# A change to a kernel

A Trainium2 kernel in raw Bass. Each change is traced through the code before it is run; then its result is given, and at the end why.

## The inputs

From the reference program:

~~~python
D_MODEL = 1024
BATCH = 1
SEQ = 512
DEPTH = 2
GRID_W = 64
CTX_LEN = 256
EPS = 1e-6
F_GROUPS = 4
F_GROUP_DIM = D_MODEL // 16
F_WIDTH = F_GROUPS * F_GROUP_DIM
M_HEADS = 4
M_HEAD_DIM = 3 * D_MODEL // 32
M_WIDTH = M_HEADS * M_HEAD_DIM
M_CHUNK = 64
K_CONV = 5
A_HEADS = 4
A_NOPE = 64
A_ROPE = 32
A_V = 3 * D_MODEL // 32
A_WIDTH = A_HEADS * A_V
Q_LORA = D_MODEL // 4
KV_LORA = D_MODEL // 8
Q_BLOCK = 128
ROPE_THETA = 10000.0
MLP_HIDDEN = 4 * D_MODEL
IN_WIDTHS = (F_WIDTH, M_WIDTH, M_WIDTH, M_WIDTH, M_WIDTH, 4 * M_HEADS, Q_LORA, KV_LORA, A_ROPE)
IN_WIDTH = F_WIDTH + 4 * M_WIDTH + 4 * M_HEADS + Q_LORA + KV_LORA + A_ROPE
MIX_WIDTH = F_WIDTH + M_WIDTH + A_WIDTH
HEAD_DIM = 64
A_Q_HEADS = 8
A_KV_HEADS = 2
B_GROUPS = ((128, 1), (512, 4), (2048, 16))
B_HEADS = 4
N_B = len(B_GROUPS)
D_FF = 4 * D_MODEL
A_Q_W = A_Q_HEADS * HEAD_DIM
A_KV_W = A_KV_HEADS * HEAD_DIM
B_W = B_HEADS * HEAD_DIM
IN_W = sum(IN_SIZES)
_drawn_inputs = setup_inputs
def setup_inputs(seed=0):
    out = dict(first_inputs(seed))
    for name, value in second_inputs(seed + 1).items():
        if name != "x":
            out[name + "_2"] = value
    return out
def setup_inputs(seed=0):
    import zlib
    import numpy as np
    out = dict(_drawn_inputs(seed))
    spreads = {}
    factors = {'g_norm1': 8.0,
     'g_norm2': 4.667,
     'g_mlstm': 8.0,
     'g_q_norm': 8.0,
     'g_kv_norm': 8.0,
     'g_final': 3.007,
     'g_mix_2': 4.308,
     'q_norm_a_2': 8.0,
     'k_norm_a_2': 8.0,
     'q_norm_b_2': 8.0,
     'k_norm_b_2': 8.0}
    for name, (base, spread) in spreads.items():
        noise = np.random.default_rng([zlib.crc32(name.encode()), seed]).standard_normal(out[name].shape)
        drawn = base * np.exp(spread * noise) if base else spread * noise
        out[name] = __import__('jax').numpy.asarray(drawn.astype(out[name].dtype))
    for name, factor in factors.items():
        out[name] = (out[name] * factor).astype(out[name].dtype)
    return out
~~~

## The kernel

This version passes the check below. Parts that the changes do not touch are left out, as marked.

~~~python
from contextlib import ExitStack, contextmanager
import concourse.bass as bass
from concourse import mybir
P = 128
D = 1024
KC = D // P
S = 512
C = 256
T_ALL = S + C
NT = S // P
NTC = T_ALL // P
EPS = 1e-6
MH, MD = 4, 96
NOPE, ROPE, AV = 64, 32, 96
# ... lines 15 to 20 left out
PCOLS = 128
NEG = -1e30
PB, PG1, PG2, PGQ, PGKV, PBI, PBF, PCONV, PGM = 0, 48, 56, 64, 66, 67, 68, 69, 109
PQA, PKA, PQB = 64, 65, 66
MODT = 24
MASK_COLS = 2 * 448 + 2 * P
MOD_FIRST, MOD_RING = 6, 3
MOD_EARLY, MOD_NORM, MOD_FOLD = 14, 4, 6
# ... lines 29 to 45 left out
    def next(self, key, k=1):
        self.count[key] = self.count.get(key, 0) + k
        return self._value(key)
# ... lines 49 to 70 left out
def program(nc, io, per_pass):
    with ExitStack() as ctx:
        def sb(name, shape, dt=F32):
            return ctx.enter_context(nc.sbuf_tensor(name, shape, dt))
        def sem(name):
            return ctx.enter_context(nc.semaphore(name))
# ... lines 77 to 87 left out
        prm = sb("prm", [P, PCOLS])
# ... lines 89 to 101 left out
        def area(off, *shape, parts=P):
            n = 1
            for s in shape:
                n *= s
            assert off + n <= ARENA, (off, shape)
            v = arena[0:parts, off:off + n]
            if len(shape) == 2:
                v = v.rearrange("p (a b) -> p a b", b=shape[1])
            if len(shape) == 3:
                v = v.rearrange("p (a b c) -> p a b c", b=shape[1], c=shape[2])
            return v
# ... lines 113 to 117 left out
        job_dve = sem("job_for_dve")
        pair_free = [sem(f"pair_free{i}") for i in range(4)]
# ... lines 120 to 124 left out
        const_in = {n: sem(f"const_in_{n}") for n in ("start", "fourier", "mla", "gqa", "dilated", "mask", "prm")}
# ... lines 126 to 128 left out
        act_pool = sem("act_pool")
# ... lines 130 to 138 left out
        decay_free = sem("decay_free")
        negm_in = sem("negm_rows_spread")
        negm_out = sem("negm_rows_out")
# ... lines 142 to 147 stand in the diff
        mla_scores = sem("mla_scores_for_max")
        mla_shift = sem("mla_shift_ready")
        mla_by_key = sem("mla_scores_by_key")
# ... lines 151 to 251 left out
        a_kr, a_ks = a_p[0], a_p[1]
        q_hi, q_lo, q_32 = ([v[0:96, h, :] for h in range(MH)] for v in (h_hi, h_lo, H32))
        k_hi, k_lo, k_32 = ([v[0:96, MH + h, :] for h in range(MH)] for v in (h_hi, h_lo, H32))
# ... lines 255 to 261 stand in the diff
        B0 = 2 * P + 2 * S
        g_qh, g_ql = u6_hi[:, 0:4, :], u6_lo[:, 0:4, :]
        g_kh, g_kl = u6_hi[:, 4, :], u6_lo[:, 4, :]
        g_nm, g_sel = u6_hi[:, 5, :], u6_lo[:, 5, 0:P]
        g_va = [area(B0 + i * S, NT, P) for i in range(2)]
        GR0 = B0 + 2 * S
        g_sq = [area(GR0 + i * S, S) for i in range(2)]
        g_qg = [area(GR0 + (2 + i) * S, S) for i in range(2)]
# ... lines 270 to 275 stand in the diff
        g_y = [area(GR0 + (7 + i) * S, S) for i in range(2)]
        d_v = area(B0, 3 * NT, 2, 192)
        d_mask = area(B0 + 3 * NT * 384, MASK_COLS)
        R0 = B0 + 3 * NT * 384 + MASK_COLS
        r_sq = [area(R0 + i * S, S) for i in range(2)]
        r_qg = [area(R0 + (2 + i) * S, S) for i in range(2)]
        r_r = [area(R0 + (4 + i) * S, S) for i in range(2)]
        r_qc = [area(R0 + (6 + i) * S, S) for i in range(2)]
# ... lines 284 to 289 stand in the diff
        d_mx = [mxg[:, 8 * i:8 * i + 8].rearrange("p (a b) -> p a b", b=2) for i in range(3)]
        gate = [area(i * KC * S, KC, S) for i in range(2)]
        mx_f = [area(2 * KC * S + i * S, S) for i in range(4)]
# ... lines 293 to 302 left out
        def bank(b):
            return pp[b // 2][:, (b % 2) * S:(b % 2 + 1) * S]
# ... lines 305 to 327 left out
        def dil_mask(n):
            at, k = ((0, 448), (448, 448), (896, P), (896 + P, P))[n]
            m = d_mask[:, at:at + k].unsqueeze(1)
# ... lines 331 to 364 left out
        def decay_parts(j, d, ctx_q):
            cols, diag = spans(j, d, ctx_q)
# ... lines 367 to 379 left out
        def _(sp):
            t = Tally(sp, "sp", per_pass)
            def mod_tile(ti, slot):
                sp.dma_start(mod_first[slot].rearrange("p a b -> p (a b)"), io["modw"][ti]).then_inc(mod_in[slot], 16)
# ... lines 384 to 390 left out
            for slot in range(2):
                sp.wait_ge(w_lo_done, t.next(w_lo_done))
                sp.dma_start(raw[slot][:], io["wt"][slot]).then_inc(raw_in[slot], 16)
# ... lines 394 to 401 left out
            with t.loop(n_tiles // 2 - 1, "tiles") as i:
                for slot in range(2):
                    sp.wait_ge(w_lo_done, t.next(w_lo_done))
                    sp.dma_start(raw[slot][:], io["wt"][i * 2 + (2 + slot)]).then_inc(raw_in[slot], 16)
            for slot in range(2):
                sp.wait_ge(raw_in[slot], 16 * (n_tiles // 2))
# ... lines 408 to 411 left out
        def _(pe):
# ... lines 413 to 423 left out
            def take_pair(p):
                pe.wait_ge(pair_free[p], t.next(pair_free[p]))
            def pair_read(p):
                pe.wait_ge(pair_free[p], t.now(pair_free[p], 1))
            def tile():
                slot = t.tile % 2
                t.tile += 1
                pe.wait_ge(w_lo_done, t.next("w_pe") + 2)
                return w_hi[slot], w_lo[slot]
# ... lines 433 to 455 left out
            def shift_products(w, p, k):
                for c in range(2):
                    cols = slice(k * 256 + c * P, k * 256 + (c + 1) * P)
# ... lines 459 to 508 left out
            def first_mod():
                pe.wait_ge(dve_pe, t.next(dve_pe))
                rows = (pp[0], pp[1], pp[0], pp[2])
                def folded(f):
                    pe.wait_ge(fold_done, f + 1)
                    for c in range(2):
                        for v in range(2):
                            at = S + (MODT - MOD_FOLD + f) * 4 + c * 2 + v
# ... lines 517 to 530 left out
            def mod_row(ti, slot, out):
                pe.wait_ge(mod_in[slot], t.next(mod_in[slot], 16))
# ... lines 533 to 535 left out
            def turn(g, rows, blocks):
                pe.wait_ge(rows_in, t.next(rows_in))
                for c in range(blocks):
                    at = S + 16 * g + 2 * c
# ... lines 540 to 568 left out
            def first_down(w, n):
# ... lines 570 to 581 left out
                for c in range(2):
                    part(c, (3,)).then_inc(job_dve, 1)
# ... lines 584 to 617 left out
            def fourier(n):
# ... lines 619 to 639 left out
                for c in range(2):
                    cols = [slice(c * 256 + a * P, c * 256 + (a + 1) * P) for a in range(2)]
# ... lines 642 to 648 left out
            def mlstm(n):
# ... lines 650 to 658 left out
                for p, src in ((0, gi), (1, ga)):
# ... lines 660 to 662 left out
                    mm.then_inc(job_dve if p == 0 else job_act, 1)
                pair_read(3)
                for i, p in enumerate((2, 3, 0)):
                    take_pair(p)
                    for a in range(2):
                        for c in range(3):
                            at = 384 * a + P * c
# ... lines 670 to 676 left out
                def turn_output(p):
# ... lines 678 to 682 left out
                    mm.then_inc(job_dve, 1)
                project()
                for h in range(MH):
# ... lines 686 to 702 left out
                    for j in range(NTC):
# ... lines 704 to 707 left out
                        for d in range(2):
                            pe.wait_ge(weighted, t.next(weighted))
                            for lo, hi in spans(j, d, ctx_q)[0]:
                                for at in range(lo, hi, P):
                                    i = at // P
                                    col = i * 97 if i < NT else S + (i - NT) * 97
# ... lines 714 to 725 left out
            def mla(n):
# ... lines 727 to 748 left out
                def keys(i, p):
                    at = 2 * MH * P + i * P
                    plain_job(p, [(pp[p][:, a:b], a_hw[:, at:at + P], a_ckv[:, a:b], True, True)
                                  for a, b in segments(T_ALL)], job_act)
                def values(i, p):
                    at = 2 * MH * P + MH * NOPE
# ... lines 755 to 769 left out
                def by_key(s):
                    h, c = s // NTC, s % NTC
                    take_pair(s % 2)
                    cols = segments(S if c < NT else n)
# ... lines 774 to 822 left out
                take_pair(2)
# ... lines 824 to 832 left out
                def part(c, heads):
                    for h in heads:
                        for i, (a, b) in enumerate(passes(w, U)):
# ... lines 836 to 841 left out
                for c in range(3):
                    take_pair(c)
                    part(c, range(3))
                pe.wait_ge(mla_y, t.next(mla_y))
                for c in range(3):
                    part(c, (3,)).then_inc(job_dve, 1)
                take_pair(3)
                part(3, range(MH)).then_inc(tile_used, 1)
                w = tile()
                for c in range(4):
                    feature_job(w, MH, 96, c * P, P, 512, U, n, c, tile_used if c == 3 else job_dve)
            def bank_product(w, c0, width, slot, signal, k_wait=None):
                take_pair(slot)
                for k in range(KC):
                    if k_wait:
                        k_wait(k)
                    for i, (a, b) in enumerate(passes(w, H)):
# ... lines 859 to 870 stand in the diff
                        take_pair(1)
                    for k in ks:
                        for n, (a, b) in enumerate(passes(w, H)):
                            mm = pe.matmul(bank(1), a[:, k * 256 + P:(k + 1) * 256], b[:, k, 0:S],
                                           start=(k == 0 and n == 0), stop=(k == KC - 1 and n == 2))
                    return mm
                def turned():
                    take_pair(1)
                    for c in range(NT):
                        mm = pe.transpose(bank(1)[:, c * P:(c + 1) * P], g_vt[:, c * P:(c + 1) * P], ident[:])
                    mm.then_inc(job_act, 1)
                def maxima(j, part=range(NT)):
# ... lines 883 to 885 left out
                    for i in part:
                        pe.wait_ge(max_done, t.next(max_done))
                        for n in range(len(halves[0][0])):
                            for kv in range(2):
                                q, k = halves[kv][0][n]
                                mm = pe.matmul(bank(4 + 2 * (i % 2) + kv), q[:, i * P:(i + 1) * P], k,
                                               start=(n == 0), stop=(n == len(halves[0][0]) - 1))
                        mm.then_inc(max_scores, 1)
                def scores(s):
# ... lines 895 to 897 left out
                    for n in range(len(halves[0][0])):
                        for kv in range(2):
                            q, k = halves[kv][0][n]
                            pe.matmul(bank(2 * (s % 2) + kv), k[:, c * P:(c + 1) * P], q, start=(n == 0), stop=False)
                    if s == 0:
                        pe.wait_ge(maxt_sb, t.next(maxt_sb))
                    for kv in range(2):
                        nm, sel = halves[kv][1]
                        mm = pe.matmul(bank(2 * (s % 2) + kv), sel, nm, start=False, stop=True)
                    mm.then_inc(st_ready, 1)
                def outputs(s):
# ... lines 909 to 912 left out
                    for kv in range(2):
                        mm = pe.matmul(bank(4 + 2 * (j % 2) + kv), g_va[kv][:, c, :], g_p[s % 3][:, kv, :],
                                       start=(c == 0), stop=(c == NT - 1))
                    mm.then_inc(st_used, 1)
                take_pair(0)
                take_pair(1)
                raw_first_jobs(tile(), (bank(0), bank(1)), S, False, tail_places(S), 2, (job_dve, tile_used), layer == 2)
# ... lines 920 to 941 stand in the diff
                turned()
                maxima(2, late)
# ... lines 944 to 947 left out
                for i in range(NT):
                    mm = pe.transpose(bank(2)[0:8, i * P:(i + 1) * P], g_mx[:, i, :], ident[:])
# ... lines 950 to 958 left out
            def dilated():
                pe.wait_ge(const_in["dilated"], t.next("dilated", 16))
                def take_unit(b):
                    if b == 0:
                        pe.wait_ge(dl_unit_free, t.next(dl_unit_free))
                    else:
                        take_pair(2)
                        take_pair(3)
                def scores(n, b, by_key):
# ... lines 968 to 973 left out
                    for at, width, c, w in dil_blocks(n):
                        for fixed, window in ((hi[0], hi[1]), (lo[0], hi[1]), (hi[0], lo[1])):
                            for hh in range(2):
                                rows = slice(64 * hh, 64 * hh + 64)
                                mm = pe.matmul(dil_unit(b)[:, hh, at:at + width], dil_block(fixed, n, c)[rows],
# ... lines 979 to 997 left out
                def shifted(n, b):
# ... lines 999 to 1001 left out
                    for at, width, shift in parts:
                        for hh in range(2):
                            rows = slice(64 * hh, 64 * hh + 2)
                            mm = pe.matmul(dil_unit(b)[:, hh, at:at + width],
# ... lines 1006 to 1011 left out
                def outputs(pr, n):
# ... lines 1013 to 1015 left out
                    for i, (at, width, c, w) in enumerate(dil_blocks(n)):
                        for hh in range(2):
# ... lines 1018 to 1020 left out
                            mm = pe.matmul(out, v, d_p[(4 * pr + n) % 3][:, hh, at:at + width],
                                           start=(n == i == 0), stop=(n == 3), skip_group_check=True)
                    mm.then_inc(dl_used, 1)
                def values(w, i):
                    take_pair(i)
                    for a in range(2):
                        tok = slice((2 * i + a) * P, (2 * i + a + 1) * P)
                        for k in range(KC):
                            for n, (x_, w_) in enumerate(passes(H, w)):
                                mm = pe.matmul(bank(i)[:, a * 256:(a + 1) * 256], x_[:, k, tok],
# ... lines 1031 to 1033 left out
                def turned(c):
                    take_pair(c)
                    for r in range(NT):
                        mm = pe.transpose(bank(c)[:, r * P:(r + 1) * P], d_vt[c][:, r * P:(r + 1) * P], ident[:])
                    mm.then_inc(job_act, 1)
                for pr in range(2):
# ... lines 1040 to 1042 left out
                        outputs(0, 3)
                    for i in range(6):
                        if pr + i and i + 1 < 6:
# ... lines 1046 to 1052 stand in the diff
                        pe.wait_ge(st_free, t.now(st_free, 2))
                        maxima(0, 0)
                        maxima(1, 1)
# ... lines 1056 to 1098 left out
            def gates():
# ... lines 1100 to 1106 left out
                for _ in range(4):
                    w = tile()
                    for c in range(2):
# ... lines 1110 to 1116 left out
                        mm.then_inc(tile_used if c else job_dve, 1)
# ... lines 1118 to 1141 left out
        def _(act):
# ... lines 1143 to 1150 left out
            def finish(ins, *signals):
                ins.then_inc(own_act, 1)
                act.wait_ge(own_act, t.next(own_act))
                for s in signals:
                    act.sem_inc(s, 1)
            def split():
                slot = t.tile % 2
                t.tile += 1
                act.wait_ge(raw_in[slot], t.next(raw_in[slot], 16))
                act.wait_ge(tile_used, t.next("split"))
                act.activation(w_hi[slot][:], raw[slot][:], ACT.Copy).then_inc(w_hi_done, 1)
            def job(last=False, ahead=0):
                if last:
                    act.wait_ge(tile_used, t.now("split", 1 - ahead))
                else:
                    act.wait_ge(job_act, t.next(job_act))
            def rsqrt_mean(out, psum, width, p, to=act_dve):
                finish(act.activation(out, psum, ACT.Ln, bias=eps[0:out.shape[0], 0:1], scale=1.0 / width),
                       *([pair_free[p]] if p is not None else []))
                act.activation(out, out, ACT.Exp, scale=-0.5).then_inc(to, 1)
            def exp_table():
                act.preload_act_table_set("natural_log_exp_and_others")
            def load_mod(layer, slots, i, s, slot=None):
                slot = s if slot is None else slot
                act.dma_start(slots[slot].rearrange("p a b -> p (a b)"),
                              io["modw"][i * len(slots) + (layer * MODT + s)]).then_inc(mod_in[slot], 16)
            def first_mod():
                act.dma_start(prm[:], io["prm"][0]).then_inc(const_in["prm"], 16)
# ... lines 1179 to 1181 left out
                act.activation(cact[:], cvec, ACT.Exp, scale=-1.0).then_inc(act_dve, 1)
# ... lines 1183 to 1216 left out
            def raw_square(j, n, p, double=False):
# ... lines 1218 to 1222 left out
                act.activation(n_sq[j % 2][:, 0:n], x[:, j, 0:n], ACT.Square).then_inc(act_pool if j < KC - 1 else last_sq, 1)
# ... lines 1224 to 1227 left out
            def raw_norm(n, which, places, r, ring, first=None, early=None, double=False):
# ... lines 1229 to 1233 left out
                if double:
                    act.activation(n_r[:, 0:S], r[:, 0:S], ACT.Exp, scale=-1.0).then_inc(act_dve, 1)
                    act.activation(first_root, halves(r[:, 0:S]), ACT.Exp, scale=-0.5)
                    act.wait_ge(dve_act, t.next(dve_act))
                    act.activation(n_r[:, 0:S], n_r[:, 0:S], ACT.Ln, bias=eps[:, 0:1], scale=1.0 / D).then_inc(act_dve, 1)
                    act.wait_ge(dve_act, t.next(dve_act))
                act.activation(r[:, 0:n], r[:, 0:n], ACT.Exp, scale=-0.5).then_inc(act_dve, 1)
# ... lines 1241 to 1254 left out
            def norm(n, which):
# ... lines 1256 to 1258 left out
                act.activation(n_r[:, 0:n], n_r[:, 0:n], ACT.Exp, scale=-0.5).then_inc(act_dve, 1)
# ... lines 1260 to 1265 left out
            def mlp(n, layer):
# ... lines 1267 to 1269 left out
                def group(i, last, first=False):
# ... lines 1271 to 1273 left out
                    for half in range(2):
# ... lines 1275 to 1284 left out
                        for c in range(2):
# ... lines 1286 to 1289 left out
                            act.activation(u_hi[:, 2 * half + c, 0:n], m_r[c][:, 0:n], ACT.Square).then_inc(hid_hi, 1)
# ... lines 1291 to 1304 left out
                if layer < 3:
                    act.dma_start(prm[:], io["prm"][layer + 1]).then_inc(const_in["prm"], 16)
# ... lines 1307 to 1429 left out
            def mla(n, layer):
# ... lines 1431 to 1449 left out
                ins.then_inc(act_pool, 1)
# ... lines 1451 to 1492 left out
                for h in range(2):
                    ins = act.activation(a_shift[h][:, 0:n], pp[2][0:MH, 0:n], ACT.Copy, scale=-1.0)
                finish(ins, mla_shift)
                for s in range(MH * NTC):
# ... lines 1497 to 1500 left out
                    act.activation(a_p[s % 3][:, 0:k], pp[s % 2][:, 0:k], ACT.Exp, scale=96 ** -0.5)\
# ... lines 1502 to 1511 left out
                for i in range(2):
                    if i:
                        split()
# ... lines 1515 to 1524 stand in the diff
            def gqa_tables():
                act.dma_start(arena[:, 0:B0], io["brope"][0]).then_inc(const_in["gqa"], 16)
                act.activation(g_sel, ident[:], ACT.Copy)
            def first_rope():
                for i in range(2):
                    act.wait_ge(first_out, t.next(first_out))
# ... lines 1531 to 1542 stand in the diff
                def turned():
                    job()
                    src = bank(1).rearrange("p (a b) -> p a b", b=P)
                    act.activation(g_va[0][:, :, 0:64], src[:, :, 0:64], ACT.Copy)
                    act.activation(g_va[1][:, :, 64:128], src[:, :, 64:128], ACT.Copy).then_inc(pair_free[1], 1)
                rope_root(g_r[0])
                split()
                scaled(2, 0, False)
                rope_root(g_r[1])
                scaled(3, 1, True)
                rope_root(g_r[0])
                split()
                scaled(4, 0, False)
                rope_root(g_r[1])
                rope_root(g_r[0])
# ... lines 1558 to 1560 left out
                act.activation(g_nm[0:8, :], bank(2)[0:8, :], ACT.Copy, scale=-1.0)
                act.activation(g_nm[64:72, :], bank(2)[0:8, :], ACT.Copy, scale=-1.0).then_inc(maxt_sb, 1)
                act.dma_start(arena[:, 0:B0], io["brope"][1]).then_inc(const_in["dilated"], 16)
                def sums(j):
                    act.wait_ge(st_used, t.now("st_base") + 4 * (j + 1) + 3)
                    act.activation(g_sum[0:64, :], bank(4 + 2 * (j % 2))[64:128, :], ACT.Copy)
                    act.activation(g_sum[64:128, :], bank(5 + 2 * (j % 2))[0:64, :], ACT.Copy).then_inc(act_dve, 1)
# ... lines 1568 to 1570 left out
                for s in range(4 * NT):
                    act.wait_ge(st_ready, t.next(st_ready))
                    act.wait_ge(st_used, t.next(st_used))
                    act.activation(g_p[s % 3].rearrange("p a b -> p (a b)"), pp[s % 2][:], ACT.Exp, scale=64 ** -0.5)\
# ... lines 1575 to 1582 left out
                t.next("st_base", 4 * NT)
            def dilated():
                def project(i, ahead=False):
# ... lines 1586 to 1592 stand in the diff
                    job(last=i == 1)
                    for a in range(2):
                        src = bank(i)[:, a * 256:(a + 1) * 256].rearrange("p (r h d) -> p r h d", r=2, h=2)
                        ins = act.activation(placed(0, 2 * i + a, slice(0, 2)), src, ACT.Copy)
                    ins.then_inc(pair_free[i], 1)
                def by_feature(c):
                    job(last=c == 1)
                    act.activation(d_vt[c].rearrange("p (r u) -> p r u", r=NT), residue(bank(c)), ACT.Copy)\
                       .then_inc(pair_free[c], 1)
                def turned(g, c):
                    job()
                    out = d_v[:, 4 * g:4 * g + 4, c, :].rearrange("p r (h d) -> p r h d", h=3)[:, :, 0:3:2, :]
                    act.activation(out, bank(c).rearrange("p (r h d) -> p r h d", r=NT, h=2), ACT.Copy)\
# ... lines 1606 to 1610 left out
                def probs(pr, n, b):
# ... lines 1612 to 1614 left out
                    finish(act.activation(d_p[(4 * pr + n) % 3][:, :, 0:k], dil_unit(b)[:, :, 0:k], ACT.Exp,
                                          scale=64 ** -0.5),
                           dl_probs, *((pair_free[2], pair_free[3]) if b else (dl_unit_free,)))
                def sums():
                    act.wait_ge(dl_used, t.next(dl_used, 4) + 3)
                    act.activation(d_sum[0:64], halves(bank(6)[64:128, :]), ACT.Copy)
                    act.activation(d_sum[64:128], halves(bank(7)[0:64, :]), ACT.Copy).then_inc(act_dve, 1)
# ... lines 1622 to 1723 left out
        def _(dve):
# ... lines 1725 to 1739 left out
            def finish(ins, *signals):
                ins.then_inc(own_dve, 1)
                dve.wait_ge(own_dve, t.next(own_dve))
                for s in signals:
                    dve.sem_inc(s, 1)
            def split():
                slot = t.tile % 2
# ... lines 1747 to 1751 left out
            def job(last=False):
                if last:
                    dve.wait_ge(tile_used, t.now("split", 1))
                else:
                    dve.wait_ge(job_dve, t.next(job_dve))
# ... lines 1757 to 1819 left out
            def first_mod():
# ... lines 1821 to 1843 left out
                dve.wait_ge(const_in["prm"], t.next("prm", 16))
                dve.wait_ge(rows_turned, 3)
                set_half(0, PG1)
            def set_half(which, col, final=False):
                at = 24 * which
# ... lines 1849 to 1861 left out
            def next_half_mod(layer):
                dve.wait_ge(const_in["prm"], t.next("prm", 16))
# ... lines 1864 to 1895 left out
            def first_rope():
# ... lines 1897 to 1899 left out
                for c in range(2):
                    job(last=c == 1)
                    dve.tensor_tensor(late_y[c], bank(c), late_r[:, 0:S], ALU.mult).then_inc(first_out, 1)
# ... lines 1903 to 1980 left out
            def mlstm(n):
# ... lines 1982 to 2062 left out
                for h in range(MH):
# ... lines 2064 to 2080 left out
                    for j in range(NTC):
                        job()
                        dve.wait_ge(pv_done, t.next(pv_done))
                        for d in range(2):
                            cols, _ = spans(j, d, ctx_q)
# ... lines 2086 to 2100 left out
            def mla(n):
# ... lines 2102 to 2194 left out
                for i in range(2):
                    if i:
                        split()
                    for c in range(4):
# ... lines 2199 to 2207 stand in the diff
                finish(dve.tensor_tensor(tm, tm, root, ALU.mult))
                finish(dve.tensor_copy(hi, source))
                finish(dve.tensor_tensor(lo, source, back, ALU.subtract), rope_done)
# ... lines 2211 to 2217 stand in the diff
                        src = pp[2 + i % 2][:].rearrange("p (a b) -> p a b", b=S)
                        dve.tensor_reduce(g_mx[:, i, 2 * j:2 * j + 2], src, AX.X, ALU.max).then_inc(max_done, 1)
                rope(0)
# ... lines 2221 to 2233 left out
                for j in range(4):
# ... lines 2235 to 2239 left out
                    dve.tensor_tensor(y[0:64, :], bank(4 + 2 * (j % 2))[0:64, :], g_sum[0:64, :], ALU.mult)
                    finish(dve.tensor_tensor(y[64:128, :], bank(5 + 2 * (j % 2))[64:128, :], g_sum[64:128, :], ALU.mult),
# ... lines 2242 to 2247 left out
            def dilated():
                def rope(i):
                    g, a = i // 2, i % 2
                    hi, back, lo = (dil_part(t6, th, g, a) for t6, th in ((u6_hi, h_hi), (U632, H32), (u6_lo, h_lo)))
                    source = r_tm
# ... lines 2253 to 2259 stand in the diff
                def freed(b):
                    return (pair_free[2], pair_free[3]) if b else (dl_unit_free,)
                def maxima(n, b):
                    finish(masked(n, b))
                    if n < 2:
                        for at, width, c, _ in dil_blocks(n):
                            ins = dve.tensor_reduce(d_mx[0][:, c, :], dil_unit(b)[:, :, at:at + width], AX.X, ALU.max)
# ... lines 2267 to 2282 left out
                def scaled(pr):
                    heard()
                    finish(dve.reciprocal(d_sum, d_sum))
                    dve.tensor_tensor(d_y[pr][0:64], halves(bank(6)[0:64, :]), d_sum[0:64], ALU.mult)
                    finish(dve.tensor_tensor(d_y[pr][64:128], halves(bank(7)[64:128, :]), d_sum[64:128], ALU.mult),
# ... lines 2288 to 2379 left out
        def _(pool):
# ... lines 2381 to 2389 left out
            def add_squares(n, double=False):
                for j in range(KC - 1):
                    pool.wait_ge(act_pool, t.next(act_pool))
# ... lines 2393 to 2434 left out
            def mla():
# ... lines 2436 to 2438 left out
                pool.wait_ge(act_pool, t.next(act_pool))
                for h in range(MH):
                    pool.wait_ge(own_pool, t.next(own_pool))
                    ins = pool.tensor_tensor(k_lo[h][R], a_kr[R, :], k_32[h][R], ALU.subtract)
# ... lines 2443 to 2449 stand in the diff
            pool.memset(eps[:], EPS)
            barrier()
# ... lines 2452 to 2462 left out
            for layer in range(2, 4):
# ... lines 2464 to 2466 left out
                rope_cos(range(5), g_qg, g_qc)
                pool.wait_ge(const_in["dilated"], t.next("dilated", 16))
                rope_cos(range(2), r_qg, r_qc)
                pool.wait_ge(st_free, t.next(st_free, 4) + 2)
                pool.memset(d_v[:, :, :, 64:128], 1.0)
                rope_cos(range(2, 12), r_qg, r_qc)
# ... lines 2473 to 2477 left out
def _w_tile(w, cols=None, rows=P):
    import numpy as np
    k = w.shape[0] // rows
    t = np.zeros((P, TILE), w.dtype)
    t[:rows, :k * w.shape[1]] = w.reshape(k, rows, -1).transpose(1, 0, 2).reshape(rows, -1)
# ... lines 2483 to 2491 left out
def _weights(a):
    import numpy as np
    tiles = []
    fw, mw = 256, MH * MD
    for l in range(2):
# ... lines 2497 to 2502 left out
        g = np.zeros((D, 100), w.dtype)
# ... lines 2504 to 2506 left out
        tiles.append(_w_tile(np.concatenate([g, w[:, v0:v0 + 128]], 1)))
        tiles.append(_w_tile(w[:, v0 + 128:v0 + 384]))
        qk = [_w_tile(np.concatenate([w[:, b + MD * h:b + MD * (h + 1)] for b in (q0, k0)], 1)) for h in range(MH)]
# ... lines 2510 to 2514 left out
        kr = np.zeros((D, 128), w.dtype)
        kr[:, 64:96] = w[:, kr0:kr0 + 32]
        kr[:, 96:128] = w[:, kr0:kr0 + 32][:, _swap32()]
        tiles.append(_w_tile(np.concatenate([w[:, ckv0:ckv0 + 128], kr], 1)))
# ... lines 2519 to 2521 left out
        oa = o[fw + mw:]
        for c in range(2):
# ... lines 2524 to 2530 stand in the diff
            tiles.append(_w_tile(np.concatenate(pair, 1)))
        for pr in range(2):
            for g in range(3):
                b = 768 + 768 * g + 128 * pr
                tiles.append(_w_tile(np.concatenate([w[:, b:b + 128], w[:, b + 256:b + 384]], 1)))
# ... lines 2536 to 2541 left out
        ba = a["w_branch_a_2"][l].reshape(2, 4, 64, D).transpose(1, 0, 2, 3).reshape(512, D)
        br = np.concatenate([ba, a["w_branch_b_2"][l]], 0)
        for i in range(4):
            tiles.append(_w_tile(br[:, 256 * i:256 * (i + 1)]))
        for i in range(4):
# ... lines 2547 to 2552 stand in the diff
def _angles(dim, pos):
    import numpy as np
    inv = (10000.0 ** (-(np.arange(dim // 2, dtype=np.float32) * np.float32(2.0 / dim)))).astype(np.float32)
    return pos.astype(np.float32)[None, :] * inv[:, None]
def _constants():
    import numpy as np
    f4 = np.float32
    def dft(n):
        k = np.arange(n)
        ang = 2 * np.pi * ((k[:, None] * k[None, :]) % n) / n
        return np.cos(ang), np.sin(ang)
    c64, s64 = dft(FG)
    fb = np.zeros((P, 256))
# ... lines 2566 to 2570 left out
    for n in (S, C):
        c, s = dft(n)
        for m in (c, -s):
            m = m / np.sqrt(n * FG)
            parts.append(m.reshape(n // P, P, n).transpose(1, 0, 2).reshape(P, -1))
    fconst = np.concatenate(parts + [fb], 1).astype(f4)
    row, col = np.arange(S) // 64, np.arange(S) % 64
    a8 = [_angles(16, q) for q in (row, col)]
    mrope = np.zeros((P, 2 * S), f4)
    mrope[64:96, 0:S] = np.concatenate([np.cos(a8[0]), np.cos(a8[0]), np.cos(a8[1]), np.cos(a8[1])])
    mrope[96:128, S:] = np.concatenate([-np.sin(a8[0]), np.sin(a8[0]), -np.sin(a8[1]), np.sin(a8[1])])
    a16 = [_angles(32, q) for q in (row, col)]
    a32 = _angles(64, np.arange(S))
    brope = np.zeros((2, P, B_COLS), f4)
# ... lines 2585 to 2601 stand in the diff
    near = np.where(np.abs(u[:, None] - u[None, :]) <= 64, 0.0, NEG)
    comb = np.where((u[:, None] - u[None, :]) % 4 == 0, 0.0, NEG)
    mask = np.concatenate([band[:, 64:], band, band, band[:, :192], near, comb], 1).astype(f4)
    return dict(fconst=fconst, mrope=mrope, brope=brope, mask=mask, ident=np.eye(P, dtype=f4))
B_COLS = 2 * P + 2 * S
def _pack(a):
    import numpy as np
# ... lines 2609 to 2611 left out
    def cols(v):
        return v.reshape(-1, P).T
    x = np.concatenate([a["x"][0], a["ctx"][0]], 0)
    out["xt"] = np.ascontiguousarray(x.T.reshape(KC, P, T_ALL).transpose(1, 0, 2).reshape(P, -1))
    out["gfin"] = np.ascontiguousarray(cols(a["g_final"]))
    prm = np.zeros((4, P, PCOLS), f4)
    cv = np.zeros((4, P, KC, 2), f4)
    modw = np.zeros((4 * MODT, P, KC * 256), f4)
    headw = np.zeros((2, P, HEADW), f4)
    for l in range(4):
# ... lines 2622 to 2626 left out
        prm[l, :, PB:PB + 48] = cols(b[i])
        prm[l, :, PG1:PG1 + 8] = cols(g1[i])
        prm[l, :, PG2 if first else PG2:(PG2) + 8] = cols(g2[i])
        cv[l, :, :, 0], cv[l, :, :, 1] = cols(c0), cols(c1)
        modw[l * MODT:(l + 1) * MODT] = w[i].reshape(KC, P, MODT, 256).transpose(2, 1, 0, 3).reshape(MODT, P, -1)
        if first:
            prm[l, :, PGQ:PGQ + 2] = cols(a["g_q_norm"][i])
            prm[l, :, PGKV] = a["g_kv_norm"][i]
            bg = a["b_gates"][i].reshape(2, 2, MH)
            for d in range(2):
                prm[l, 32 * d:32 * d + MH, PBI] = bg[d, 0]
                prm[l, 32 * d:32 * d + MH, PBF] = bg[d, 1]
            prm[l, 0:MD, PCONV:PCONV + 40] = a["conv_qk"][i].reshape(5, 8, MD).transpose(2, 1, 0).reshape(MD, 40)
            prm[l, 0:MD, PGM:PGM + MH] = a["g_mlstm"][i].reshape(MH, MD).T
            parts, ukv = [], a["w_ukv"][i].reshape(P, MH, NOPE + AV)
            for h in range(MH):
                uq = a["w_uq"][i][:, 96 * h:96 * (h + 1)]
                uq = np.concatenate([uq, uq[:, 64:][:, _swap32()]], 1)
                parts += [uq[0:P], uq[P:]]
# ... lines 2646 to 2653 stand in the diff
    out.update(prm=prm, cv=np.ascontiguousarray(cv.transpose(1, 0, 2, 3).reshape(P, -1)), modw=modw, headw=headw)
    return out
_OUT = (P, KC, S)
# ... lines 2657 to 2661 left out
def kernel(**inputs):
    import numpy as np
    import concourse.bacc as bacc
    from concourse.bass_utils import run_bass_kernel_spmd as run
# ... lines 2666 to 2672 left out
    return np.ascontiguousarray(y.transpose(2, 1, 0).reshape(1, S, D))
~~~

## The check

Each version is built for the chip and then run in the instruction-level simulator with its race detector on. The run must end, and the outputs must be finite and agree with the reference within bounds. A version can fail by a data race, a semaphore race, a deadlock, NaN or inf, wrong values, a read of memory that it has not written, or a refusal by the build. The simulator fills memory that was never written with NaN and refuses most reads of bytes that still belong to an earlier tile.

## Change 1, to the kernel above

~~~diff
--- before.py
+++ after.py
@@ -142,6 +142,8 @@
         weighted = sem("scores_weighted")
         sq_free = sem("square_free")
         rope_done = sem("rope_done")
+        rope_gained = sem("rope_gained")
+        rope_partner = [sem(f"rope_partner_in{i}") for i in range(2)]
         pv_done = sem("pv_done")
         num_free = sem("num_free")
         mla_ready = sem("mla_head_split")
@@ -255,7 +257,6 @@
         a_shift, a_sel = ([v[96:96 + MH, at + h, :] for h in range(MH)] for v, at in ((h_hi, 0), (h_hi, MH)))
         q_ext, k_ext = ([h_hi[0:96 + MH, at + h, :] for h in range(MH)] for at in (0, MH))
         a_mx = mxg[:, 0:NTC * MH].rearrange("p (a b) -> p a b", b=MH)
-        b_perm = area(0, P)
         b_blk = area(P, P)
         b_cos = area(2 * P, S)
         b_sin = area(2 * P + S, S)
@@ -270,6 +271,7 @@
         g_r = [area(GR0 + (4 + i) * S, S) for i in range(2)]
         g_qc = [area(GR0 + (6 + i) * S, S) for i in range(2)]
         g_tm = area(GR0 + 8 * S, S)
+        g_qs = [area(GR0 + 16 * S + i * S, S) for i in range(2)]
         g_vt = area(GR0 + 9 * S, S)
         g_p = [area(GR0 + 2 * i * S, 2, S) for i in range(3)]
         g_sum = area(GR0 + 6 * S, S)
@@ -284,6 +286,7 @@
         r_tm = area(R0 + 8 * S, S)
         d_p = [area(R0 + (9 + 2 * i) * S, 2, S) for i in range(3)]
         d_nat = area(R0 + 15 * S, S)
+        r_qs = [area(R0 + (13 + i) * S, S) for i in range(2)]
         d_vt = r_sq
         d_y = [x[:, 2 * i:2 * i + 2, S:T_ALL] for i in range(2)]
         d_sum, d_res = x[:, 4:6, S:T_ALL], x[:, 6:8, S:T_ALL]
@@ -859,12 +862,10 @@
                         mm = pe.matmul(bank(slot), a[:, k * width + c0:k * width + c0 + P], b[:, k, 0:S],
                                        start=(k == 0 and i == 0), stop=(k == KC - 1 and i == 2))
                 mm.then_inc(signal, 1)
-            def bank_rope(slot, sq, qg):
+            def bank_rope(slot, sq):
                 pair_read(slot)
                 take_pair(2)
                 pe.matmul(bank(2), b_blk, sq, start=True, stop=True).then_inc(job_act, 1)
-                take_pair(3)
-                pe.matmul(bank(3), b_perm, qg, start=True, stop=True).then_inc(job_dve, 1)
             def gqa(layer):
                 def by_feature(w, ks):
                     if 0 in ks:
@@ -920,22 +921,22 @@
                 for p in range(2, 4):
                     pair_read(p)
                 pe.wait_ge(const_in["gqa"], t.next("gqa", 16))
-                bank_rope(0, g_sq[0], g_qg[0])
+                bank_rope(0, g_sq[0])
                 w = tile()
                 bank_product(w, 0, 256, 0, job_act, h_wait)
-                bank_rope(1, g_sq[1], g_qg[1])
+                bank_rope(1, g_sq[1])
                 bank_product(w, P, 256, 1, tile_used)
-                bank_rope(0, g_sq[0], g_qg[0])
+                bank_rope(0, g_sq[0])
                 t.next(rope_done)
                 early, late = range(2), range(2, NT)
                 maxima(0, early)
                 w = tile()
                 bank_product(w, 0, 256, 0, job_act)
-                bank_rope(1, g_sq[1], g_qg[1])
+                bank_rope(1, g_sq[1])
                 maxima(0, late)
                 by_feature(w, range(4))
                 maxima(1, early)
-                bank_rope(0, g_sq[0], g_qg[0])
+                bank_rope(0, g_sq[0])
                 by_feature(w, range(4, KC)).then_inc(tile_used, 1)
                 maxima(1, late)
                 maxima(2, early)
@@ -1046,7 +1047,7 @@
                             if i % 2:
                                 w = tile()
                             bank_product(w, (i + 1) % 2 * P, 256, (i + 1) % 2, job_act if i % 2 else tile_used)
-                        bank_rope(i % 2, r_sq[i % 2], r_qg[i % 2])
+                        bank_rope(i % 2, r_sq[i % 2])
                     if pr == 0:
                         w = tile()
                         values(w, 0)
@@ -1515,10 +1516,16 @@
                     for c in range(4):
                         raw_square(4 * i + c, n, c)
                         raw_high(4 * i + c, n, 1, False)
-            def rope_scaled(slot, col, qg, sq):
+            def partner(i, qs, qg):
+                act.wait_ge(rope_gained, t.next(rope_gained))
+                for at in range(0, P, 64):
+                    for a, b in ((at, at + 32), (at + 32, at)):
+                        act.dma_start(qs[a:a + 32, :], qg[b:b + 32, :]).then_inc(rope_partner[i], 16)
+            def rope_scaled(slot, col, i, qg, sq, qs):
                 act.wait_ge(rope_done, t.next(rope_done))
-                act.activation(qg, bank(slot), ACT.Copy, scale=prm[:, col:col + 1]).then_inc(act_pool, 1)
+                act.activation(qg, bank(slot), ACT.Copy, scale=prm[:, col:col + 1]).then_inc(rope_gained, 1)
                 act.activation(sq, bank(slot), ACT.Square).then_inc(pair_free[slot], 1)
+                partner(i, qs, qg)
             def rope_root(out):
                 job()
                 rsqrt_mean(out, bank(2), 64, 2)
@@ -1531,12 +1538,13 @@
                     act.wait_ge(rope_done, t.next(rope_done))
                     col = PKA if i == 0 else PQA
                     act.activation(g_qg[i], late_y[i], ACT.Identity, bias=scaled_bias[:, i:i + 1],
-                                   scale=prm[:, col:col + 1]).then_inc(act_pool, 1)
+                                   scale=prm[:, col:col + 1]).then_inc(rope_gained, 1)
                     act.activation(g_sq[i], late_y[i], ACT.Square, bias=bias[:, i, 0:1]).then_inc(pair_free[i], 1)
+                    partner(i, g_qs[i], g_qg[i])
             def gqa():
                 def scaled(i, slot, last):
                     job(last=last)
-                    rope_scaled(slot, PQA, g_qg[i % 2], g_sq[i % 2])
+                    rope_scaled(slot, PQA, i % 2, g_qg[i % 2], g_sq[i % 2], g_qs[i % 2])
                 def by_feature():
                     job(last=True)
                     act.activation(g_vt, bank(1), ACT.Copy).then_inc(pair_free[1], 1)
@@ -1586,7 +1594,7 @@
                     if i % 2 == 0 and not ahead:
                         split()
                     job(last=i % 2 == 1)
-                    rope_scaled(i % 2, PQB + i, r_qg[i % 2], r_sq[i % 2])
+                    rope_scaled(i % 2, PQB + i, i % 2, r_qg[i % 2], r_sq[i % 2], r_qs[i % 2])
                 def placed(g, c, heads):
                     return d_v[:, 4 * g + c, heads, :].rearrange("p r (h d) -> p r h d", h=3)[:, :, 0:3:2, :]
                 def values(i):
@@ -2199,9 +2207,9 @@
                         job(last=c == 3)
                         raw_residual(j, n, c, 16, 1, n, False)
                         j += 1
-            def bank_rope(tm, qc, root, hi, lo, source, back):
-                job()
-                finish(dve.tensor_tensor(tm, bank(3), b_sin, ALU.mult), pair_free[3])
+            def bank_rope(tm, i, qs, qc, root, hi, lo, source, back):
+                dve.wait_ge(rope_partner[i], t.next(rope_partner[i], 64))
+                finish(dve.tensor_tensor(tm, qs, b_sin, ALU.mult))
                 dve.wait_ge(pool_dve, t.next(pool_dve))
                 finish(dve.tensor_tensor(tm, tm, qc, ALU.add))
                 heard()
@@ -2211,7 +2219,7 @@
             def gqa(layer):
                 def rope(i):
                     hi, lo = (g_kh, g_kl) if i == 0 else (g_qh[:, i - 1, :], g_ql[:, i - 1, :])
-                    bank_rope(g_tm, g_qc[i % 2], g_r[i % 2], hi, lo, g_tm, hi.bitcast(F32))
+                    bank_rope(g_tm, i % 2, g_qs[i % 2], g_qc[i % 2], g_r[i % 2], hi, lo, g_tm, hi.bitcast(F32))
                 def maxima(j, part=range(NT)):
                     for i in part:
                         dve.wait_ge(max_scores, t.next(max_scores))
@@ -2253,7 +2261,7 @@
                     if g:
                         source = r_tm.rearrange("p (u a b) -> p a b u", a=2, b=2)
                         hi, back, lo = (v.rearrange("p a (b u) -> p a b u", b=2) for v in (hi, back, lo))
-                    bank_rope(r_tm, r_qc[i % 2], r_r[i % 2], hi, lo, source, back)
+                    bank_rope(r_tm, i % 2, r_qs[i % 2], r_qc[i % 2], r_r[i % 2], hi, lo, source, back)
                 def masked(n, b):
                     dve.wait_ge(dl_scores, t.next(dl_scores))
                     return dve.tensor_tensor(dil_scores(b, n), dil_scores(b, n), dil_mask(n), ALU.add)
@@ -2443,7 +2451,7 @@
                     ins.then_inc(own_pool if h < MH - 1 else pool_dve, 1)
             def rope_cos(part, qg, qc):
                 for i in part:
-                    pool.wait_ge(act_pool, t.next(act_pool))
+                    pool.wait_ge(rope_gained, t.next(rope_gained))
                     pool.wait_ge(rope_done, t.next(rope_done))
                     pool.tensor_tensor(qc[i % 2], qg[i % 2], b_cos, ALU.mult).then_inc(pool_dve, 1)
             pool.memset(ones[:], 1.0)
@@ -2524,7 +2532,7 @@
             tiles.append(_w_tile(oa[:, c * 512:(c + 1) * 512], rows=AV))
         tiles += _mlp_tiles(a["w_up"][l], a["w_down"][l])
     for l in range(2):
-        w = a["w_in_2"][l]
+        w = a["w_in_2"][l][:, _turned_columns()]
         heads = [np.concatenate([w[:, 64 * b:64 * b + 64] for b in (j, j + 4)], 1) for j in range(4)]
         keys, values = w[:, 512:640], w[:, 640:768]
         for pair in ((keys, heads[0]), (heads[1], heads[2]), (heads[3], values)):
@@ -2547,6 +2555,14 @@
             tiles.append(_w_tile(a["w_out_2"][l][:, 256 * i:256 * (i + 1)]))
         tiles += _mlp_tiles(a["w_ff1_2"][l], a["w_ff2_2"][l])
     return np.stack(tiles + [tiles[0]] * 2)
+def _turned_head():
+    import numpy as np
+    return np.arange(64).reshape(2, 2, 16).transpose(1, 0, 2).reshape(-1)
+def _turned_columns():
+    import numpy as np
+    cols = np.arange(768 * 4 + 2048)
+    cols[:640] = (64 * np.arange(10)[:, None] + _turned_head()[None, :]).reshape(-1)
+    return cols
 def _swap32():
     import numpy as np
     return np.arange(32).reshape(2, 2, 8)[:, ::-1].reshape(-1)
@@ -2585,17 +2601,12 @@
     blk = np.zeros((P, P))
     blk[:64, :64] = blk[64:, 64:] = 1.0
     tabs = [
-        (np.concatenate([np.cos(v) for v in (a16[0], a16[0], a16[1], a16[1])]),
-         np.concatenate([-np.sin(a16[0]), np.sin(a16[0]), -np.sin(a16[1]), np.sin(a16[1])]),
-         np.arange(64).reshape(2, 2, 16)[:, ::-1].reshape(-1)),
-        (np.concatenate([np.cos(a32), np.cos(a32)]), np.concatenate([-np.sin(a32), np.sin(a32)]),
-         np.arange(64).reshape(2, 32)[::-1].reshape(-1)),
+        (np.concatenate([np.cos(a16[0]), np.cos(a16[1]), np.cos(a16[0]), np.cos(a16[1])]),
+         np.concatenate([-np.sin(a16[0]), -np.sin(a16[1]), np.sin(a16[0]), np.sin(a16[1])])),
+        (np.concatenate([np.cos(a32), np.cos(a32)]), np.concatenate([-np.sin(a32), np.sin(a32)])),
     ]
-    for b, (cos, sin, partner) in enumerate(tabs):
-        perm = np.zeros((P, P))
-        for half in range(2):
-            perm[64 * half + partner, 64 * half + np.arange(64)] = 1.0
-        brope[b] = np.concatenate([perm, blk, np.tile(cos, (2, 1)), np.tile(sin, (2, 1))], 1)
+    for b, (cos, sin) in enumerate(tabs):
+        brope[b] = np.concatenate([np.zeros((P, P)), blk, np.tile(cos, (2, 1)), np.tile(sin, (2, 1))], 1)
     u = np.arange(P)
     far = np.arange(256)[None, :] - u[:, None]
     band = np.where((far >= 0) & (far <= 128), 0.0, NEG)
@@ -2646,8 +2657,8 @@
             parts += [ukv[:, :, :NOPE].reshape(P, -1), ukv[:, :, NOPE:].reshape(P, -1)]
             headw[l] = np.concatenate(parts, 1)
         else:
-            prm[l, :, PQA] = np.tile(a["q_norm_a_2"][i], 2)
-            prm[l, :, PKA] = np.tile(a["k_norm_a_2"][i], 2)
+            prm[l, :, PQA] = np.tile(a["q_norm_a_2"][i][_turned_head()], 2)
+            prm[l, :, PKA] = np.tile(a["k_norm_a_2"][i][_turned_head()], 2)
             for g in range(3):
                 prm[l, :, PQB + 2 * g] = np.tile(a["q_norm_b_2"][i, g], 2)
                 prm[l, :, PQB + 2 * g + 1] = np.tile(a["k_norm_b_2"][i, g], 2)
~~~

### Trace

1. The diff, in order.
- New semaphores: `rope_gained` and `rope_partner[0..1]`.
- `b_perm` goes.
- `g_qs` is added at `GR0 + 16*S`, `r_qs` at `R0 + 13*S`.
- PE `bank_rope` loses `take_pair(3)`, the `b_perm` matmul and its `job_dve` increment; the call sites lose `qg`.
- ACT gains `partner`: one wait and four 32-row DMAs from `qg` to `qs`. Two producers of `qg` now signal `rope_gained` instead of `act_pool`.
- DVE `bank_rope` loses `job()` and `pair_free[3]`, waits `rope_partner[i]` by 64, and multiplies `qs` by `b_sin`.
- Pool `rope_cos` waits `rope_gained`.
- Host side: `_turned_head`, `_turned_columns`, new rope tables with zeros in place of the permutation, and turned gains.

2. Are the turned columns the same function? `_turned_head` gives 0..15, 32..47, 16..31, 48..63, that is row-first, column-first, row-second, column-second. The new cosines are row, column, row, column; the sines are minus, minus, plus, plus in the same order. The partner of every lane is the other half of 32 rows. `cols[:640]` turns eight query heads and two key heads; values from 640 on stay put. Both q and k turn alike, so the dot products agree. The gains turn too, and the dilated heads already paired halves. The values match.

3. Do four copies cover the rows? `at` = 0 gives (0,32) and (32,0); `at` = 64 gives (64,96) and (96,64). All 128 rows of `qs` are written, fp32 to fp32, SBUF to SBUF. Every copy adds 16, so a trip adds 64, and the DVE target is 64, then 128. A partial count cannot reach 64, since the four copies together make exactly 64.

4. Can the next trip's increments meet an older wait? `rope_scaled` waits `rope_done` before each trip. The two-slot ring implies two primed counts, though the priming is left out. Trip 2 then needs the third count, which is rope 0's `finish(..., rope_done)`. Rope 0 has by then passed its wait for 64 and read `qs`. The same chain frees `qg` from the DMA reads and from Pool, because DVE waits `pool_dve` first.

5. Does a copy read `qg` too early? `act.wait_ge(rope_gained, ...)` stands before the DMAs, and that semaphore is raised by the completed ACTIVATE. Pool waits the same increasing count. The sole incrementing engine is ACT, so no mixed counts arise.

6. Pair accounting: PE takes pair 3 once less per rope and DVE frees it once less. `job_dve` falls by one on both sides. Later unit-1 jobs call `take_pair(3)` themselves. These balance.

7. New space. B0 = 256 + 1024 = 1280, GR0 = 2304, so `g_qs` is 10496..11520. R0 = 1280 + 4608 + 1152 = 7040, so `r_qs` is 13696..14720; `d_nat` already reaches 15232, so both fit. `g_qs` overlaps `r_qc` and `r_tm`. Pool writes `r_qc` only after `const_in["dilated"]`, whose DMA ACT issues after the last GQA rope has fed the maxima. The places of `late_y` and the norm scratch are left out.

8. `r_qs` equals `d_p[2]`. That slot holds probabilities for pair 0, n = 2 and pair 1, n = 1. In pair 0 all ropes come before. For pair 1, ACT writes `r_qs[0]` after `job()` on a PE product; `outputs(0, 3)` opens pair 1, so `outputs(0, 2)` appears earlier in PE order, and matmuls complete in order. The exact place of that product is left out. Nothing printed shows a clash.

9. What waits went away with DVE's `job()`? It was met by the `b_perm` matmul. PE issued that after `pe.wait_ge(const_in["gqa"], ...)`, so DVE inherited the arrival of `arena[:, 0:B0]`, which holds `b_sin`. What orders that table now? The first rope in DVE runs `dve.wait_ge(rope_partner[i], ...)` and then at once `dve.tensor_tensor(tm, qs, b_sin, ALU.mult)`. The `pool_dve` wait and `heard()` both come after this read.

10. Following `rope_partner[0]` back: ACT `first_rope` waits `first_out`, `rope_done` and `rope_gained`. `first_out` comes from DVE after a PE job of `raw_first_jobs`, which PE issues before its wait on `const_in["gqa"]`. No printed link passes through `const_in["gqa"]`. DVE's printed code has no such wait; three lines at the head of its `first_rope` are left out.

11. Does the queue order it? The table load and the partner copies are both issued from ACT. The Trainium skill's DMA page says that two DMAs through the same engine or queue are not ordered, and that the ordering to rely on is the first one's completion semaphore. The same page makes each semaphore increment a strongly ordered write behind that SDMA engine's earlier writes. With 32 partitions k is 16, so silicon may well have landed the table. Whether the race detector credits that is not shown.

12. Dilated: is `b_sin` covered there? PE `dilated()` begins with `pe.wait_ge(const_in["dilated"], ...)`, and its products feed ACT's `job` for the later ropes, which comes before their partner copies. DVE inherits the arrival by that route in those ropes. The writes to `hi` and `lo` stay behind `heard()`, whose root comes from the `b_blk` matmul, so PE's older reads remain ordered.

13. Weighing: arithmetic, counts, slots and space hold on the printed lines. An open edge is the GQA table DMA's write of `b_sin` against DVE's read in rope 0, lost with the removed `job()`. It exists in the order of every schedule, even if the load usually lands first, so a race detector would be expected to report it. A hidden DVE wait or credit for ACT queue order would close it. The forecast is a data race.

Verdict before the run: it fails with a data race (chance of passing: 36 in 100).

### Result

The version passed the check. It also gave the right result on a Trainium2 chip.

## Why change 1 passed

A near version failed with a semaphore race:

~~~text
SemaphoreRace: DVE (I-19885) waits for semaphore $148 rope_partner_in >= 64, which can be met by Activation (I-14953) (incremented it to 16), Activation (I-14954) (incremented it to 32), Activation (I-14955) (incremented it to 48), Activation (I-14956) (incremented it to 64) and also by Activation (I-14962) (incremented it to 80), Activation (I-14963) (incremented it to 96), Activation (I-14964) (incremented it to 112), Activation (I-14965) (incremented it to 128): on hardware the wait may pass after either.
~~~

From that version to this one:

~~~diff
--- before.py
+++ after.py
@@ -144,5 +144,5 @@
         rope_done = sem("rope_done")
         rope_gained = sem("rope_gained")
-        rope_partner = sem("rope_partner_in")
+        rope_partner = [sem(f"rope_partner_in{i}") for i in range(2)]
         pv_done = sem("pv_done")
         num_free = sem("num_free")
@@ -1517,14 +1517,14 @@
                         raw_square(4 * i + c, n, c)
                         raw_high(4 * i + c, n, 1, False)
-            def partner(qs, qg):
+            def partner(i, qs, qg):
                 act.wait_ge(rope_gained, t.next(rope_gained))
                 for at in range(0, P, 64):
                     for a, b in ((at, at + 32), (at + 32, at)):
-                        act.dma_start(qs[a:a + 32, :], qg[b:b + 32, :]).then_inc(rope_partner, 16)
-            def rope_scaled(slot, col, qg, sq, qs):
+                        act.dma_start(qs[a:a + 32, :], qg[b:b + 32, :]).then_inc(rope_partner[i], 16)
+            def rope_scaled(slot, col, i, qg, sq, qs):
                 act.wait_ge(rope_done, t.next(rope_done))
                 act.activation(qg, bank(slot), ACT.Copy, scale=prm[:, col:col + 1]).then_inc(rope_gained, 1)
                 act.activation(sq, bank(slot), ACT.Square).then_inc(pair_free[slot], 1)
-                partner(qs, qg)
+                partner(i, qs, qg)
             def rope_root(out):
                 job()
@@ -1541,9 +1541,9 @@
                                    scale=prm[:, col:col + 1]).then_inc(rope_gained, 1)
                     act.activation(g_sq[i], late_y[i], ACT.Square, bias=bias[:, i, 0:1]).then_inc(pair_free[i], 1)
-                    partner(g_qs[i], g_qg[i])
+                    partner(i, g_qs[i], g_qg[i])
             def gqa():
                 def scaled(i, slot, last):
                     job(last=last)
-                    rope_scaled(slot, PQA, g_qg[i % 2], g_sq[i % 2], g_qs[i % 2])
+                    rope_scaled(slot, PQA, i % 2, g_qg[i % 2], g_sq[i % 2], g_qs[i % 2])
                 def by_feature():
                     job(last=True)
@@ -1595,5 +1595,5 @@
                         split()
                     job(last=i % 2 == 1)
-                    rope_scaled(i % 2, PQB + i, r_qg[i % 2], r_sq[i % 2], r_qs[i % 2])
+                    rope_scaled(i % 2, PQB + i, i % 2, r_qg[i % 2], r_sq[i % 2], r_qs[i % 2])
                 def placed(g, c, heads):
                     return d_v[:, 4 * g + c, heads, :].rearrange("p r (h d) -> p r h d", h=3)[:, :, 0:3:2, :]
@@ -2208,6 +2208,6 @@
                         raw_residual(j, n, c, 16, 1, n, False)
                         j += 1
-            def bank_rope(tm, qs, qc, root, hi, lo, source, back):
-                dve.wait_ge(rope_partner, t.next(rope_partner, 64))
+            def bank_rope(tm, i, qs, qc, root, hi, lo, source, back):
+                dve.wait_ge(rope_partner[i], t.next(rope_partner[i], 64))
                 finish(dve.tensor_tensor(tm, qs, b_sin, ALU.mult))
                 dve.wait_ge(pool_dve, t.next(pool_dve))
@@ -2220,5 +2220,5 @@
                 def rope(i):
                     hi, lo = (g_kh, g_kl) if i == 0 else (g_qh[:, i - 1, :], g_ql[:, i - 1, :])
-                    bank_rope(g_tm, g_qs[i % 2], g_qc[i % 2], g_r[i % 2], hi, lo, g_tm, hi.bitcast(F32))
+                    bank_rope(g_tm, i % 2, g_qs[i % 2], g_qc[i % 2], g_r[i % 2], hi, lo, g_tm, hi.bitcast(F32))
                 def maxima(j, part=range(NT)):
                     for i in part:
@@ -2262,5 +2262,5 @@
                         source = r_tm.rearrange("p (u a b) -> p a b u", a=2, b=2)
                         hi, back, lo = (v.rearrange("p a (b u) -> p a b u", b=2) for v in (hi, back, lo))
-                    bank_rope(r_tm, r_qs[i % 2], r_qc[i % 2], r_r[i % 2], hi, lo, source, back)
+                    bank_rope(r_tm, i % 2, r_qs[i % 2], r_qc[i % 2], r_r[i % 2], hi, lo, source, back)
                 def masked(n, b):
                     dve.wait_ge(dl_scores, t.next(dl_scores))
~~~

The easiest place to break is the count of the partner copies. Each rope trip issues four ACT DMAs that add 16 each, and DVE waits for 64 before it reads `qs`. Two trips, one per slot, can be in flight together.

In the near version both trips incremented one `rope_partner`. The message says DVE's wait for 64 could be met by I-14953 to I-14956, which count to 64, and also by I-14962 to I-14965, which count on to 128. The Trainium skill's DMA page gives the same rule: two DMAs in flight that share a semaphore can fill each other's count, so each in-flight slot needs its own.

Here `rope_partner = [sem(f"rope_partner_in{i}") for i in range(2)]`, `.then_inc(rope_partner[i], 16)` and `dve.wait_ge(rope_partner[i], t.next(rope_partner[i], 64))` keep the slots apart. Within a slot only the four copies of one trip make its 64. The reuse two trips later stands behind ACT's wait on `rope_done`, which DVE raises after that wait and read.

The GQA table load has no printed direct wait on DVE. The DMA page makes a semaphore increment land after every earlier write from that SDMA engine. Both the 128-partition table and the 32-row copies use 16 engines, which supports the chip result. What the race detector credited is not printed.

The trace in hindsight. Step 13 went wrong; steps 9 to 11 hold on the printed lines. Step 9 rightly saw that the removed `job()` had carried PE's wait on `const_in["gqa"]`. Step 13 then took the lack of a printed link as a probable race, although step 10 had noted unseen lines in DVE's `first_rope`.

Step 11 rightly set the rule that two DMAs are not ordered beside the strongly ordered increments, found that the chip may well have landed the table, and left the detector open. Step 13 gave that finding too little weight. Here DVE reads after the full count of a later DMA. `act.dma_start(arena[:, 0:B0], io["brope"][0])` comes before the partner copies on ACT and uses no engine that they miss, so their increments follow its data by the page. Whether this or a hidden wait satisfied the detector stays open.

Steps 3 and 4 closed the real risk for one slot, but never asked what two slots in flight would do to one shared count.

To carry over. When a ring of DMA copies replaces a compute product, check that every increment a wait does not count is ordered after that wait or after the increments it counts, for example by one completion semaphore for each slot in flight, and that the slot's next copies wait for its last reader. For a table whose old wait is removed, check which later completion covers its landing before calling it a race.
